# A change to a kernel

A Trainium2 kernel in raw Bass. Each change is traced through the code before it is run; then its result is given, and at the end why.

## The inputs

From the reference program:

~~~python
D_MODEL = 1024
BATCH = 1
SEQ = 1024
DEPTH = 1
D_MIX = D_MODEL
D_REC = D_MIX // 2
N_REC_BLOCKS = 8
REC_BLOCK = D_REC // N_REC_BLOCKS
CONV_WIDTH = 4
RGLRU_C = 8.0
D_ATT = D_MIX - D_REC
HEAD_DIM = 64
N_HEADS = D_ATT // HEAD_DIM
Q_BLOCK = 128
D_IN_PROJ = 2 * D_REC + 3 * D_ATT + N_HEADS
N_EXPERTS = 32
TOP_K = 4
D_EXPERT = D_MODEL
SWIGLU_LIMIT = 7.0
SWIGLU_ALPHA = 1.702
EXPERT_BLOCK = 128
EPS = 1e-6
kernel_name = "hybrid_rglru_fox_moe_layer"
_drawn_inputs = setup_inputs
def setup_inputs(seed: int = 0) -> dict:
    key = jax.random.key(seed)
    ks = jax.random.split(key, 24)
    f32 = jnp.float32
    L = DEPTH
    def nrm(k, shape, scale):
        return jax.random.normal(k, shape, f32) * scale
    a0 = jax.random.uniform(ks[9], (L, D_REC), f32, 0.9, 0.999)
    sig = a0 ** (1.0 / RGLRU_C)
    rg_lambda = jnp.log(sig) - jnp.log1p(-sig)
    return {
        "x": nrm(ks[0], (BATCH, SEQ, D_MODEL), 1.0),
        "ln1_w": 1.0 + nrm(ks[1], (L, D_MODEL), 0.02),
        "w_in": nrm(ks[2], (L, D_MODEL, D_IN_PROJ), D_MODEL ** -0.5),
        "conv_w": nrm(ks[3], (L, CONV_WIDTH, D_REC), CONV_WIDTH ** -0.5),
        "conv_b": nrm(ks[4], (L, D_REC), 0.02),
        "w_rg_a": nrm(ks[5], (L, N_REC_BLOCKS, REC_BLOCK, REC_BLOCK), REC_BLOCK ** -0.5),
        "b_rg_a": nrm(ks[6], (L, D_REC), 0.02),
        "w_rg_i": nrm(ks[7], (L, N_REC_BLOCKS, REC_BLOCK, REC_BLOCK), REC_BLOCK ** -0.5),
        "b_rg_i": nrm(ks[8], (L, D_REC), 0.02),
        "rg_lambda": rg_lambda,
        "b_forget": jax.random.uniform(ks[10], (L, N_HEADS), f32, 1.0, 4.0),
        "q_norm_w": 1.0 + nrm(ks[11], (L, HEAD_DIM), 0.02),
        "k_norm_w": 1.0 + nrm(ks[12], (L, HEAD_DIM), 0.02),
        "rec_out_norm_w": 1.0 + nrm(ks[13], (L, D_REC), 0.02),
        "attn_out_norm_w": 1.0 + nrm(ks[14], (L, D_ATT), 0.02),
        "w_out": nrm(ks[15], (L, D_MIX, D_MODEL), D_MIX ** -0.5),
        "ln2_w": 1.0 + nrm(ks[16], (L, D_MODEL), 0.02),
        "w_router": nrm(ks[17], (L, D_MODEL, N_EXPERTS), D_MODEL ** -0.5),
        "b_router": nrm(ks[18], (L, N_EXPERTS), 0.01),
        "w_gate_up": nrm(ks[19], (L, N_EXPERTS, D_MODEL, 2 * D_EXPERT), D_MODEL ** -0.5),
        "b_gate_up": nrm(ks[20], (L, N_EXPERTS, 2 * D_EXPERT), 0.02),
        "w_down": nrm(ks[21], (L, N_EXPERTS, D_EXPERT, D_MODEL), D_EXPERT ** -0.5),
        "b_down": nrm(ks[22], (L, N_EXPERTS, D_MODEL), 0.02),
    }
def setup_inputs(seed=0):
    import zlib
    import numpy as np
    out = dict(_drawn_inputs(seed))
    spreads = {}
    factors = {'b_rg_a': 4.714,
     'b_rg_i': 4.983,
     'q_norm_w': 2.759,
     'k_norm_w': 2.759,
     'b_gate_up': 6.825,
     'b_down': 7.832}
    for name, (base, spread) in spreads.items():
        noise = np.random.default_rng([zlib.crc32(name.encode()), seed]).standard_normal(out[name].shape)
        drawn = base * np.exp(spread * noise) if base else spread * noise
        out[name] = __import__('jax').numpy.asarray(drawn.astype(out[name].dtype))
    for name, factor in factors.items():
        out[name] = (out[name] * factor).astype(out[name].dtype)
    return out
~~~

## The kernel

This version passes the check below. Parts that the changes do not touch are left out, as marked.

~~~python
from contextlib import ExitStack
import concourse.bass as bass
from concourse import mybir
P = 128
D = 1024
S = 1024
T = S // P
KT = D // P
DR = 512
CT = DR // P
H, HD = 8, 64
TAPS = 4
# ... lines 13 to 18 left out
EPS = 1e-6
# ... lines 20 to 25 left out
KIB = 1024
# ... lines 27 to 30 left out
        self.eng, self.sem, self.n = eng, sem, 0
# ... lines 32 to 35 left out
def stage_a(nc, m, a):
    with ExitStack() as ctx:
        def at(name, shape, dt, off):
            return nc.alloc_sbuf_tensor_at("A_" + name, shape, dt, offset=m.base + off)
        def sem(name):
            m.done_sems.append(nc.alloc_semaphore(name="A_" + name))
            return m.done_sems[-1]
        def psum(name, shape):
            return ctx.enter_context(nc.psum_tensor("A_" + name, shape, F32))
# ... lines 45 to 62 left out
        square = at("square", [P, S], F32, o)
# ... lines 64 to 110 left out
        qk_s, sq_s, ms_mm, ms_s, rs_s, qkn_s = (sem(n) for n in ("qk_s", "sq_s", "ms_mm", "ms_s", "rs_s", "qkn_s"))
        tables, hi_s, mid_s, rest_s, rs_mm = (sem(n) for n in ("tables", "hi_s", "mid_s", "rest_s", "rs_mm"))
# ... lines 113 to 142 left out
        def _(pool):
# ... lines 144 to 152 left out
            for row, src in ((40, a.q_norm_w), (41, a.k_norm_w)):
                for half in range(2):
                    pool.dma_start(prm_rows[row:row + 1, half * HD:(half + 1) * HD], src).then_inc(prm_in, 16)
            pool.dma_start(bf[:], a.b_forget[0:1, :].to_broadcast([P, H])).then_inc(wf_in, 16)
# ... lines 157 to 189 left out
        def _(act):
            step = Chain(act, act_step)
            def split_hi(n):
                act.wait_ge(w_in_s[n % 3], 16 * (n // 3 + 1))
                if n < 16:
                    if n >= 2:
                        act.wait_ge(proj_s, n - 1)
                    act.activation(w_hi[n % 2][:], w_st[n % 3][:], ACT.Copy).then_inc(whi_s, 1)
                else:
                    if n == 16:
                        act.wait_ge(rec_s, CT)
                    act.activation(v_hi[:, :, (n - 16) * P:(n - 15) * P], w_st[n % 3][:], ACT.Copy).then_inc(whi_s, 1)
# ... lines 202 to 206 left out
            def root(t):
                act.wait_ge(rstd_pre, t + 1)
                act.activation(rstd[:, t:t + 1], ss[:, t:t + 1], ACT.Sqrt).then_inc(rstd_ok, 1)
            def h_part(g):
                half, k = g // KT, g % KT
                act.wait_ge(turned, g + 1)
                act.activation(h_hi[:, k, half * 512:(half + 1) * 512], p_g[g % 2][:, g // 2 % 2, :], ACT.Copy,
                               scale=ln1[:, k:k + 1]).then_inc(h_hi_s, 1)
# ... lines 215 to 231 left out
            def recur(c):
# ... lines 233 to 245 left out
                act.activation(rgate[:], rgate[:], ACT.Tanh, scale=decay_pos[:, c:c + 1]).then_inc(tanh_s, 1)
                act.activation(denom[:], decay[:], ACT.Square).then_inc(tanh_s, 1)
                act.wait_ge(var_s, c + 1)
                act.activation(denom[:], denom[:], ACT.Sqrt).then_inc(sqrt_s, 1)
            for n in range(16):
# ... lines 251 to 254 left out
                if n < 8 and n % 2 == 0:
# ... lines 256 to 258 left out
                    act.activation(u_pad[:, TAPS - 1:TAPS - 1 + S], pin, ACT.Copy).then_inc(u_s, 1)
                    if n == 0:
# ... lines 261 to 265 left out
                        act.activation(zexp[:, 0:CT], zabs[:, 0:CT], ACT.Exp, scale=-1.0).then_inc(lam_exp, 1)
# ... lines 267 to 274 left out
                else:
# ... lines 276 to 278 left out
                    act.activation(m.qk[:, j, :], pin, ACT.Copy).then_inc(qk_s, 1)
                    act.wait_ge(qk_s, j + 1)
                    act.activation(square[:], m.qk[:, j, :], ACT.Square).then_inc(sq_s, 1)
# ... lines 282 to 290 left out
                    if j == 1:
                        act.wait_ge(lam_abs, 2)
                        act.activation(zexp, zabs, ACT.Exp, scale=-1.0).then_inc(lam_exp, 1)
# ... lines 294 to 296 left out
                    elif j == 6:
                        act.wait_ge(rec_ms, 1)
                        act.activation(rec_rs[:], rec_rs[:], ACT.Sqrt).then_inc(rec_root, 1)
# ... lines 300 to 304 left out
            act.wait_ge(ms_s, 1)
            act.activation(rs[:], rs[:], ACT.Sqrt).then_inc(rs_s, 1)
            act.wait_ge(rs_s, 1)
            act.activation(rs_b[0:NR, :], rs[:], ACT.Copy).then_inc(hi_s, 1)
            act.wait_ge(rest_s, 1)
            act.activation(rs_b[32:32 + NR, :], rs[:], ACT.Copy).then_inc(mid_s, 1)
            act.wait_ge(c_zero, 1)
            act.wait_ge(c_s, 1)
            act.activation(m.c_b[0:H, :], c_row[:], ACT.Copy).then_inc(c_hi_s, 1)
            for t in range(T):
                act.wait_ge(v_mm, t + 1)
                act.activation(m.v[:, t, :], p_in[(t // 2) % 2][:, t % 2, :], ACT.Copy).then_inc(v_act, 1)
                if t == 0:
                    act.wait_ge(c_rest, 1)
                    act.activation(m.c_b[32:32 + H, :], c_row[:], ACT.Copy).then_inc(c_mid_s, 1)
        @block.vector
        def _(dve):
# ... lines 322 to 327 left out
            def log1p_exp(w, turn):
                e, one, diff, mask, log = (q[:, 0:w] for q in (zexp, zone, zdiff, zmask, zlog))
                dve.wait_ge(lam_exp, turn)
                dve.tensor_scalar(one, e, 1.0, None, ALU.add).then_inc(lam_one, 1)
                dve.wait_ge(lam_one, turn)
# ... lines 333 to 338 left out
                dve.wait_ge(lam_log, turn)
                step(dve.tensor_tensor(log, log, diff, ALU.mult))
                step(dve.tensor_tensor(log, log, mask, ALU.add))
            def mean(t):
                dve.wait_ge(squared, t + 1)
                step(dve.tensor_scalar(ss[:, t:t + 1], ss[:, t:t + 1], 1.0 / D, EPS, ALU.mult, ALU.add))
                dve.reciprocal(ss[:, t:t + 1], ss[:, t:t + 1]).then_inc(rstd_pre, 1)
# ... lines 346 to 381 left out
            def norm_qk(j):
                dve.wait_ge(rs_mm, j + 1)
# ... lines 384 to 386 left out
            def forget():
                dve.wait_ge(f_turned, 1)
                zz = z.rearrange("p (t h) -> p t h", h=H)
                dve.tensor_tensor(zz, p_g[1][:, 1, 0:T * H].rearrange("p (t h) -> p t h", h=H),
                                  bf[:].unsqueeze(1).to_broadcast([P, T, H]), ALU.add).then_inc(z_s, 1)
# ... lines 392 to 405 left out
            for n in range(16):
# ... lines 407 to 442 left out
                elif n == 13:
                    dve.wait_ge(rec_mm, 1)
                    step(dve.tensor_scalar(rec_rs[:], p_g[1][:].rearrange("p a b -> p (a b)"), EPS, None, ALU.add))
                    dve.reciprocal(rec_rs[:], rec_rs[:]).then_inc(rec_ms, 1)
# ... lines 447 to 457 left out
            dve.reciprocal(rs[:], rs[:]).then_inc(ms_s, 1)
# ... lines 459 to 473 left out
        def _(pe):
# ... lines 475 to 480 left out
            pe.transpose(p_g[1][:, 1, 0:50], prm_rows[0:50, :], m.ident[0:50, 0:50]).then_inc(prm_mm, 1)
            def turn(g):
                half, k = g // KT, g % KT
                pe.wait_ge(normed, 4 * half + 4)
                if g == 3:
                    pe.wait_ge(prm_s, 1)
                if g >= 4:
                    pe.wait_ge(h_lo_s, g - 3)
                for t in range(4):
                    ins = pe.transpose(p_g[g % 2][:, g // 2 % 2, t * P:(t + 1) * P],
                                       x_rows[:, 4 * half + t, k * P:(k + 1) * P], m.ident[:])
                ins.then_inc(turned, 1)
# ... lines 493 to 508 left out
            def mean_squares(j):
# ... lines 510 to 512 left out
                for g in range(QG):
                    ins = pe.matmul(p_g[0][32 * g:32 * g + NR, 0, 0:QW], m.head_cols[:, NR - 2 - 2 * j:2 * NR - 2 - 2 * j],
                                    square[:, g * QW:(g + 1) * QW], start=j == 0, stop=j == 2 * CT - 1)
                ins.then_inc(ms_mm, 1)
            def rec_squares():
                pe.wait_ge(rec_add, CT - 1)
                for half in range(2):
                    ins = pe.matmul(p_g[1][:, half, :], m.rec_ones[:], rec_all[:, half * 512:(half + 1) * 512],
                                    start=True, stop=True)
                ins.then_inc(rec_mm, 1)
            def spread_root(j):
# ... lines 524 to 531 left out
                ins.then_inc(rs_mm, 1)
            def gates(c):
# ... lines 534 to 539 left out
                for half in range(2):
                    for g, w in enumerate((wa, wi)):
                        for b in range(2):
                            r, o_ = slice(b * HD, (b + 1) * HD), (b + g) % 2 * HD
                            ins = pe.matmul(p_g[g][o_:o_ + HD, half, :], w[r, c, :],
                                            conv[c % 2][r, half * 512:(half + 1) * 512], start=True, stop=True)
                ins.then_inc(rg_mm, 1)
            for g in range(KT):
                turn(g)
            for k in range(KT):
                turn(KT + k)
# ... lines 551 to 568 left out
            for t in range(T):
                ins = pe.transpose(p_g[1][:, 1, t * H:(t + 1) * H], f_t[:, t * P:(t + 1) * P], m.ident[0:H, 0:H])
# ... lines 571 to 581 left out
            for t in range(T):
                ins = pe.transpose(p_g[1][0:H, t // 4, (t % 4) * P:(t % 4 + 1) * P], m.logf[:, t * H:(t + 1) * H],
                                   m.ident[:])
# ... lines 585 to 601 left out
def stage_b(nc, m, a):
    with ExitStack() as ctx:
        def at(name, shape, dt, off):
            return nc.alloc_sbuf_tensor_at("B_" + name, shape, dt, offset=m.base + off)
        def sem(name):
            return ctx.enter_context(nc.semaphore("B_" + name))
# ... lines 608 to 614 left out
        row_inv = at("row_inv", [P, T * H], F32, 202 * KIB + 512)
        probs_s = [at(f"probs_s{i}", [P, S // 2], F32, (160 + 2 * i) * KIB) for i in range(2)]
        square = at("square", [P, CT, 2 * P], F32, 196 * KIB)
        p_s = [ctx.enter_context(nc.psum_tensor(f"B_p_s{i}", [P, S], F32)) for i in range(2)]
        p_t = ctx.enter_context(nc.psum_tensor("B_p_t", [P, S], F32))
        p_o = [ctx.enter_context(nc.psum_tensor(f"B_p_o{i}", [P, DR], F32)) for i in range(2)]
# ... lines 621 to 627 stand in the diff
        NS = 4 * NU
        blocks = [(T - 1 - q, q) for q in range(T // 2)]
        def where(n):
            u, e = n // 4, n % 4
            return blocks[u // 4][e // 2], 2 * (u % 4) + e % 2
        def tile_of(n):
            u, e = n // 4, n % 4
            return (slim if e >= 2 else wide)[(2 * u + e % 2) % 3]
        def last_use(n):
            e, q = n % 4, 2 * (n // 4) + n % 2 - 3
            return None if q < 0 else 4 * (q // 2) + q % 2 + (2 if e >= 2 else 0)
        def turned_of(n):
            return (probs_s if n % 4 >= 2 else probs_t)[n % 2]
# ... lines 641 to 646 stand in the diff
            if h < 2:
                return [p_s[h][:, 0:512], p_s[h][:, 512:S]]
            return [p_t[:, 0:512], p_t[:, 512:S]] if h % 2 == 0 else [p_o[0][:], p_o[1][:]]
        block = ctx.enter_context(nc.Block())
        @block.sync
        def _(sp):
            for k in range(KT - 2):
                if k:
                    sp.wait_ge(wo_in, 16 * k)
                if k == 5:
                    sp.wait_ge(cs_mm, H)
                sp.dma_start(wo_raw[:, k, :], a.w_out[0, k * P:(k + 1) * P, :]).then_inc(wo_in, 16)
        @block.tensor
        def _(pe):
            def spread(h):
                if h >= 4:
                    if h - 2 in BY_DVE:
                        pe.wait_ge(cs_dve, BY_DVE[h - 2])
                    else:
                        pe.wait_ge(cs_act, BY_ACT[h - 2])
                for half, out in enumerate(spread_home(h)):
                    ins = pe.matmul(out, m.sel[:, h:h + 1].to_broadcast([3 * 32, P]),
                                    m.c_b[:, half * 512:(half + 1) * 512], start=True, stop=True)
                ins.then_inc(cs_mm, 1)
            def score_pair(n):
                i, h = where(n)
# ... lines 673 to 678 stand in the diff
                        r = slice(e * HD, (e + 1) * HD)
                        pe.matmul(p_s[e][:, c0:c1], m.qk[r, h // 2, i * P:(i + 1) * P],
                                  m.qk[r, CT + h // 2, c0:c1], start=True, stop=True)
                for e in range(2):
                    pe.matmul(p_s[e][:, L - P:L], m.ident_b[:], m.mask_b[:], start=False, stop=True,
# ... lines 684 to 714 stand in the diff
                                        turned_of(n + e)[:, b * P:(b + 1) * P], start=b == 0, stop=b == i,
                                        skip_group_check=True)
                ins.then_inc(pv_mm, 1)
            def sums(q):
# ... lines 719 to 726 stand in the diff
            pe.wait_ge(cs_dve, BY_DVE[0])
            pe.wait_ge(cs_act, BY_ACT[1])
            score_pair(0)
# ... lines 730 to 734 left out
            for u in range(NU):
                n = 4 * u
                if u + 1 < NU:
                    score_pair(n + 4)
# ... lines 739 to 752 stand in the diff
        def _(act):
            def key_rows(h):
                act.wait_ge(cs_mm, h + 1)
                for half, src in enumerate(spread_home(h)):
                    ins = act.activation(c_key[:, h, half * 512:(half + 1) * 512], src, ACT.Copy)
                ins.then_inc(cs_act, 1)
            def exps(n):
                L = P * (where(n)[0] + 1)
# ... lines 761 to 772 stand in the diff
                    act.wait_ge(sum_mm, q)
                for side in range(2):
                    act.activation(square[:, :, side * P:(side + 1) * P], m.att[:, :, rows_of(q, side)],
# ... lines 776 to 778 left out
            exps(0)
            exps(1)
            key_rows(5)
# ... lines 782 to 797 stand in the diff
                    act.activation(m.wo_hi[:, k, :], wo_raw[:, k, :], ACT.Copy).then_inc(wo_hi_s, 1)
                if u % 4 == 0 and u:
                    squares(u // 4 - 1)
            squares(T // 2 - 1)
        @block.vector
        def _(dve):
# ... lines 804 to 809 left out
            def subtract(n):
                i, h = where(n)
                L = P * (i + 1)
                dve.wait_ge(score_mm, n + 1)
                if n < 16:
                    if h in BY_DVE:
                        dve.wait_ge(cs_dve, BY_DVE[h])
# ... lines 817 to 823 stand in the diff
                dve.wait_ge(score_s, n + 1)
# ... lines 825 to 853 stand in the diff
            key_rows(4)
# ... lines 855 to 863 stand in the diff
                if u:
                    out_rows(u - 1, 1)
                keep_turned(n + 1)
# ... lines 867 to 883 stand in the diff
            return nc.alloc_sbuf_tensor_at("C_" + name, shape, dt, offset=m.base + off)
        def sem(name):
            return ctx.enter_context(nc.semaphore("C_" + name))
# ... lines 887 to 891 left out
        br_row = at("br_row", [P, E_], F32, 61 * KIB)
        h2t = [at(f"h2t{i}", [P, KT, P], F32, (96 + 4 * i) * KIB) for i in range(2)]
        x2 = [at(f"x2{i}", [P, D], F32, (104 + 4 * i) * KIB) for i in range(2)]
# ... lines 895 to 908 stand in the diff
        h2_s, h2_mm, h2t_s, log_mm, log_s = (sem(n) for n in ("h2_s", "h2_mm", "h2t_s", "log_mm", "log_s"))
        sum_out = [sem(f"sum_out{i}") for i in range(2)]
        x2_out, h2_out = [sem(f"x2_out{i}") for i in range(2)], [sem(f"h2_out{i}") for i in range(2)]
# ... lines 912 to 914 left out
        def _(sp):
            for i in range(2):
                k = KT - 2 + i
                sp.dma_start(wo_raw[:, k, :], a.w_out[0, k * P:(k + 1) * P, :]).then_inc(wo_in[i], 16)
            sp.dma_start(ln2_row[:], a.ln2_w[0:1, :].to_broadcast([P, D])).then_inc(in_s, 16)
            sp.dma_start(w_router[:], a.w_router[0].rearrange("(k p) n -> p k n", p=P)).then_inc(in_s, 16)
            sp.dma_start(br_row[:], a.b_router[0:1, :].to_broadcast([P, E_])).then_inc(in_s, 16)
# ... lines 922 to 955 left out
            step(pool.memset(m.limit[:, 0:1], float(CHUNK)))
            pool.memset(m.ones_f[:], 1.0).then_inc(tables, 1)
        @block.scalar
# ... lines 959 to 965 stand in the diff
                act.wait_ge(wo_in[i], 16)
                act.activation(m.wo_hi[:, k, :], wo_raw[:, k, :], ACT.Copy).then_inc(wo_hi_s, 1)
            for g in range(2 * CT):
                c, half = g % CT, g // CT
                r = slice(half * 512, (half + 1) * 512)
                act.wait_ge(att_n, g + 1)
                act.activation(mix_hi[:, CT + c, r], m.att[:, c, r], ACT.Copy).then_inc(mix_hi_s, 1)
            for t in range(T):
# ... lines 974 to 982 left out
                act.activation(x2_rs[:, t:t + 1], x2_ss[:, t:t + 1], ACT.Sqrt).then_inc(x2_ok, 1)
# ... lines 984 to 986 left out
                act.activation(h2t[t % 2][:, 0:4, :].rearrange("p k n -> p (k n)"), p_m[0][:], ACT.Copy).then_inc(h2t_s, 1)
                act.activation(h2t[t % 2][:, 4:8, :].rearrange("p k n -> p (k n)"), p_m[1][:], ACT.Copy).then_inc(h2t_s, 1)
        @block.vector
        def _(dve):
            step = Chain(dve, dve_step)
# ... lines 992 to 1003 stand in the diff
                        dve.wait_ge(wo_hi_s, i + 1)
                        dve.tensor_tensor(m.wo_lo[:, k, :], wo_raw[:, k, :], f32(m.wo_hi[:, k, :]),
                                          ALU.subtract).then_inc(wo_lo_s, 1)
                for c in range(CT):
                    dve.wait_ge(mix_hi_s, CT + 4 * half + c + 1)
                    dve.tensor_tensor(mix_lo[:, CT + c, r], m.att[:, c, r], f32(mix_hi[:, CT + c, r]),
                                      ALU.subtract).then_inc(mix_lo_s, 1)
            dve.wait_ge(in_s, 48)
            def logits(t):
# ... lines 1013 to 1019 left out
                step(dve.tensor_tensor(m.picked[:, q, :], m.iota_e[:].unsqueeze(1).to_broadcast([P, TOPK, E_]),
                                       m.idx_f[:, q].unsqueeze(2).to_broadcast([P, TOPK, E_]), ALU.is_equal))
                step(dve.tensor_reduce(m.chosen[:, t, :], m.picked[:, q, :].rearrange("p k e -> p e k"), AX.X, ALU.add))
                step(dve.tensor_copy(m.chosen_b[:, t, :], m.chosen[:, t, :]))
            for t in range(T):
# ... lines 1025 to 1029 left out
                dve.tensor_tensor(x2[t % 2][:], p_o[t % 2][:], x_res[t % 2][:], ALU.add).then_inc(x2_s, 1)
                dve.wait_ge(x2_sq, t + 1)
                step(dve.tensor_scalar(x2_ss[:, t:t + 1], x2_ss[:, t:t + 1], 1.0 / D, EPS, ALU.mult, ALU.add))
                dve.reciprocal(x2_ss[:, t:t + 1], x2_ss[:, t:t + 1]).then_inc(x2_pre, 1)
# ... lines 1034 to 1043 left out
        def _(pe):
            def part(t, ks):
                r = slice(t * P, (t + 1) * P)
                for half in range(2):
                    w = slice(half * 512, (half + 1) * 512)
                    for k in ks:
                        if t == 0 and k < CT:
                            pe.wait_ge(mix_lo_s, k + 1)
                        o_ = p_o[t % 2][:, w]
# ... lines 1053 to 1060 left out
            def att_part(t):
                if t == 0:
                    pe.wait_ge(wo_lo_s, 2)
                pe.wait_ge(mix_lo_s, 3 * CT if t >= 4 else 2 * CT)
                part(t, range(CT, 2 * CT)).then_inc(out_mm, 1)
            def turn(t):
                pe.wait_ge(h2_s, t + 1)
                if t:
                    pe.wait_ge(h2t_s, 2 * t)
                for k in range(KT):
                    ins = pe.transpose(p_m[k // 4][:, (k % 4) * P:(k % 4 + 1) * P], h2[t % 2][:, k * P:(k + 1) * P],
                                       m.ident[:])
                ins.then_inc(h2_mm, 1)
            def route(t):
                pe.wait_ge(h2t_s, 2 * t + 2)
                if t >= 2:
                    pe.wait_ge(log_s, t - 1)
                elif t == 0:
                    pe.wait_ge(in_s, 48)
                for k in range(KT):
# ... lines 1081 to 1086 stand in the diff
                elif t >= 2:
                    rec_part(t)
                att_part(t)
                if t:
                    turn(t - 1)
# ... lines 1092 to 1094 left out
            turn(T - 1)
            route(T - 1)
def stage_d(nc, m, a):
# ... lines 1098 to 1102 left out
    with ExitStack() as ctx:
        place = [16 * NSLOT * KIB]
        gaps = [(112 * KIB, 124 * KIB), (144 * KIB, 152 * KIB)]
        def at(name, shape, dt):
            n = 4
            for s_ in shape[1:]:
                n *= s_
            off = place[0]
            for lo, hi in gaps:
                if off < hi and off + n > lo:
                    off = hi
            place[0] = off + -(-n // 64) * 64
            assert place[0] <= 186 * KIB - 8 * KIB or off >= 181 * KIB or place[0] <= 180 * KIB
            return nc.alloc_sbuf_tensor_at("D_" + name, shape, dt, offset=m.base + off)
        def sem(name):
            return ctx.enter_context(nc.semaphore("D_" + name))
# ... lines 1119 to 1170 left out
        def _(act):
# ... lines 1172 to 1174 left out
            act.activation(m.bias[:], p_b[:, 0:24, :].rearrange("p j e -> p e j"), ACT.Copy).then_inc(bias_s, 1)
        @block.vector
        def _(dve):
            step = Chain(dve, dve_step)
            dve.tensor_tensor(ex[:], m.top8[:, :, 0:TOPK], m.top8[:, :, 0:1].to_broadcast([P, T, TOPK]),
# ... lines 1180 to 1182 left out
            step(dve.tensor_tensor(four[:], cnt[:].unsqueeze(1).to_broadcast([P, S // CHUNK, E_]),
                                   m.fulls[:].unsqueeze(2).to_broadcast([P, S // CHUNK, E_]), ALU.is_ge))
# ... lines 1185 to 1187 left out
            step(dve.tensor_tensor(over[:], rem[:].unsqueeze(1).to_broadcast([P, NV + 1, E_]),
                                   m.limit[:].unsqueeze(2).to_broadcast([P, NV + 1, E_]), ALU.is_gt))
# ... lines 1190 to 1213 left out
            step(dve.tensor_tensor(past_full[:], p_pos[:], full_rows[:].unsqueeze(1).to_broadcast([P, T, E_]), ALU.is_ge))
            step(dve.tensor_tensor(place_in[:], p_pos[:], base_full[:].unsqueeze(1).to_broadcast([P, T, E_]), ALU.add))
            step(dve.tensor_tensor(past_full[:], past_full[:], jump[:].unsqueeze(1).to_broadcast([P, T, E_]), ALU.mult))
            step(dve.tensor_tensor(place_in[:], place_in[:], past_full[:], ALU.add))
            step(dve.tensor_tensor(slot_of[:].rearrange("p (t k) e -> p t k e", k=TOPK),
                                   m.picked[:].rearrange("p (t k) e -> p t k e", k=TOPK),
                                   place_in[:].unsqueeze(2).to_broadcast([P, T, TOPK, E_]), ALU.mult))
# ... lines 1221 to 1226 left out
            for g in range(TK // GROUP):
                w = slice(GROUP * g, GROUP * (g + 1))
                dve.tensor_tensor(one_lo[:, w, :], m.iota_lo[:].unsqueeze(1).to_broadcast([P, GROUP, P]),
                                  lo_f[:, w].unsqueeze(2).to_broadcast([P, GROUP, P]), ALU.is_equal)
# ... lines 1231 to 1235 left out
            step(dve.reciprocal(esum[:], esum[:]))
# ... lines 1237 to 1252 left out
        def _(pe):
# ... lines 1254 to 1267 left out
            pe.matmul(p_eid[0:1, :], eid[:], m.ident[:], start=True, stop=True).then_inc(eid_mm, 1)
# ... lines 1269 to 1284 left out
def stage_e(nc, m, a, fast):
# ... lines 1286 to 1300 left out
    with ExitStack() as ctx:
        def at(name, shape, dt, off):
            return nc.alloc_sbuf_tensor_at(tag + "_" + name, shape, dt, offset=m.base + off)
        def sem(name):
            return ctx.enter_context(nc.semaphore(tag + "_" + name))
# ... lines 1306 to 1332 left out
        p_g, p_u, p_d, p_t = ([ctx.enter_context(nc.psum_tensor(f"{tag}_{n}{i}", [P, 2, 256], F32)) for i in range(2)]
# ... lines 1334 to 1348 left out
        def blocks(w):
# ... lines 1350 to 1480 left out
        def _(act):
            def split_hi(c):
                act.activation(w_hi[c % RI][:], staged(c % NG), ACT.Copy, scale=SW).then_inc(hi_s, 1)
# ... lines 1484 to 1490 left out
            def y_part(i, j, nb):
# ... lines 1492 to 1495 left out
                for b in range(nb):
                    ins = act.activation(y_rows[:, b, j * CW:(j + 1) * CW], p_t[j % 2][:, b, :], ACT.Copy,
                                         scale=gates[:, b:b + 1])
# ... lines 1499 to 1546 left out
        def _(dve):
# ... lines 1548 to 1575 left out
            def run():
# ... lines 1577 to 1583 left out
                def body(i, w):
# ... lines 1585 to 1631 left out
                    if fast:
                        for g in range(2 * blocks(w)):
# ... lines 1634 to 1655 left out
        def _(pe):
            def turn_rows(i, g, w, free):
# ... lines 1658 to 1660 left out
                for q in range(4):
                    k = 4 * (g % 2) + q
                    ins = pe.transpose(p_t[g % 2][:, q // 2, (q % 2) * P:(q % 2 + 1) * P],
                                       rows[:, g // 2, k * P:(k + 1) * P], m.ident[:])
                ins.then_inc(x_mm, x_step(w))
            def turn_y(i, j, w):
                nb = blocks(w)
# ... lines 1668 to 1673 left out
                for b in range(nb):
                    for h in range(2):
                        ins = pe.transpose(p_t[j % 2][:, b, h * P:(h + 1) * P],
                                           y_t[:, 2 * j + h, b * P:(b + 1) * P], m.ident[:])
                ins.then_inc(y_mm, 1)
            n_items = count(pe)
            def run():
                for g in range(NP):
                    turn_rows(0, g, CHUNK, lambda: pe.wait_ge(x_out_s, g - 1) if g >= 2 else None)
                def body(i, w):
                    def split_chunk(c, banks):
                        for h in range(2):
                            for k in range(KT):
# ... lines 1687 to 1689 left out
                                pe.matmul(o_, wh, x_hi[:, k, 0:w], start=h == 0 and k == 0, stop=False,
                                          skip_group_check=True)
                                pe.matmul(o_, wh, x_lo[:, k, 0:w], start=False, stop=False, skip_group_check=True)
                                ins = pe.matmul(o_, wl, x_hi[:, k, 0:w], start=False, stop=k == KT - 1,
                                                skip_group_check=True)
                        ins.then_inc(gu_mm, 1)
                    def whole_chunk(c, banks, x, k0=0, k1=KT):
                        for h in range(2):
                            for k in range(k0, k1):
                                ins = pe.matmul(banks[:, h, 0:w], staged(c)[:, k, h * P:(h + 1) * P], x[:, k, 0:w],
                                                start=h == 0 and k == 0, stop=k == KT - 1, skip_group_check=True)
# ... lines 1701 to 1717 left out
                    for j in range(4):
# ... lines 1719 to 1722 left out
                        if j == 0:
# ... lines 1724 to 1730 left out
                            for g in range(2, 2 * blocks(w)):
                                turn_rows(i + 1, g, w, lambda: pe.wait_ge(x_out_s, NP * (i + 1) + g - 1))
                        elif j == 1:
# ... lines 1734 to 1761 left out
def build(nc, a, stages="ABCDEF"):
# ... lines 1763 to 1765 left out
    def at(name, shape, dt, off):
        return nc.alloc_sbuf_tensor_at(name, shape, dt, offset=m.base + off)
    m.qk = at("qk", [P, 2 * CT, S], F32, 64 * KIB)
# ... lines 1769 to 1775 stand in the diff
    m.ident = at("ident", [P, P], F32, o)
    m.ident_b = at("ident_b", [P, P], BF16, o + 512)
    m.head_cols = at("head_cols", [P, 8 * CT - 2], F32, o + 768)
    m.rec_ones = at("rec_ones", [P, P], F32, o + 1280)
# ... lines 1780 to 1819 left out
    m.row_sum = at("row_sum", [P, T * H], F32, o + 2304)
# ... lines 1821 to 1860 left out
~~~

## The check

Each version is built for the chip and then run in the instruction-level simulator with its race detector on. The run must end, and the outputs must be finite and agree with the reference within bounds. A version can fail by a data race, a semaphore race, a deadlock, NaN or inf, wrong values, a read of memory that it has not written, or a refusal by the build. The simulator fills memory that was never written with NaN and refuses most reads of bytes that still belong to an earlier tile.

## Change 1, to the kernel above

~~~diff
--- before.py
+++ after.py
@@ -621,7 +621,8 @@
         cs_mm, cs_dve, cs_act = sem("cs_mm"), sem("cs_dve"), sem("cs_act")
         score_mm, score_s, neg_s, exp_s = sem("score_mm"), sem("score_s"), sem("neg_s"), sem("exp_s")
         turn_mm, turn_act, turn_dve, pv_mm = sem("turn_mm"), sem("turn_act"), sem("turn_dve"), sem("pv_mm")
-        raw_s, wo_in, wo_hi_s, wo_lo_s = sem("raw_s"), sem("wo_in"), sem("wo_hi_s"), sem("wo_lo_s")
+        wo_in, wo_hi_s, wo_lo_s = sem("wo_in"), sem("wo_hi_s"), sem("wo_lo_s")
+        norm_act, norm_dve = sem("norm_act"), sem("norm_dve")
         inv_s, out_s, sq_s, sum_mm, ms_s = sem("inv_s"), sem("out_s"), sem("sq_s"), sem("sum_mm"), sem("ms_s")
         dve_step = sem("dve_step")
         NU = T // 2 * H // 2
@@ -641,6 +642,12 @@
         def rows_of(q, side):
             i = blocks[q][side]
             return slice(i * P, (i + 1) * P)
+        def out_at(side):
+            return 2 * P * side
+        def home_of(n):
+            return p_o[1] if n % 4 >= 2 else p_t
+        def turned_no(n):
+            return n - n % 4 + (1, 3, 2, 4)[n % 4]
         BY_DVE = {0: 1, 4: 2, 6: 3}
         BY_ACT = {1: 1, 2: 2, 3: 3, 5: 4, 7: 5}
         def spread_home(h):
@@ -673,6 +680,9 @@
                 L = P * (i + 1)
                 if n:
                     pe.wait_ge(score_s, n)
+                u = n // 4
+                if n % 4 == 0 and u % 4 == 2 and u > 4:
+                    pe.wait_ge(ms_s, u // 4)
                 for c0 in range(0, L, 512):
                     c1 = min(c0 + 512, L)
                     for e in range(2):
@@ -684,31 +694,34 @@
                               skip_group_check=True).then_inc(score_mm, 1)
             def turn(n):
                 i, h = where(n)
-                pe.wait_ge(exp_s, n + 1)
-                if n:
-                    if (n - 1) % 2:
-                        pe.wait_ge(turn_dve, n // 2)
-                    else:
-                        pe.wait_ge(turn_act, (n + 1) // 2)
+                if n % 4:
+                    pe.wait_ge(norm_act, 3 * (n // 4) + n % 4)
                 else:
+                    pe.wait_ge(norm_dve, n // 4 + 1)
+                u, e = n // 4, n % 4
+                if e == 0 and u:
+                    pe.wait_ge(turn_dve, 2 * u - 1)
+                elif e == 1:
+                    pe.wait_ge(turn_act, 2 * u + 1)
+                elif e == 2 and u:
+                    pe.wait_ge(turn_dve, 2 * u)
+                elif e == 3:
+                    pe.wait_ge(turn_act, 2 * u + 2)
+                elif e == 0:
                     pe.wait_ge(cs_dve, BY_DVE[6])
+                else:
+                    pe.wait_ge(cs_act, BY_ACT[7])
                 for b in range(i + 1):
-                    ins = pe.transpose(p_t[:, b * P:(b + 1) * P], tile_of(n)[:, b * P:(b + 1) * P], m.ident[:])
+                    ins = pe.transpose(home_of(n)[:, b * P:(b + 1) * P], tile_of(n)[:, b * P:(b + 1) * P], m.ident[:])
                 ins.then_inc(turn_mm, 1)
             def weigh(u, side):
                 n, q = 4 * u + 2 * side, u // 4
                 i, h = where(n)
                 pe.wait_ge(turn_act, 2 * u + 1 + side)
                 pe.wait_ge(turn_dve, 2 * u + 1 + side)
-                pe.wait_ge(inv_s, u + 1)
-                if u:
-                    pe.wait_ge(out_s, 2 * u - 1 + side)
-                elif side == 0:
-                    pe.wait_ge(cs_act, BY_ACT[7])
-                o = 2 * P * side
-                for e in range(2):
-                    pe.matmul(p_o[0][e * HD:(e + 1) * HD, o + P:o + 2 * P],
-                              row_inv[:, n + e:n + e + 1].to_broadcast([P, HD]), m.ident[:], start=True, stop=True)
+                if u or side:
+                    pe.wait_ge(out_s, 2 * u + side)
+                o = out_at(side)
                 for b in range(i + 1):
                     for e in range(2):
                         ins = pe.matmul(p_o[0][e * HD:(e + 1) * HD, o:o + P], m.v[:, b, (h + e) * HD:(h + e + 1) * HD],
@@ -719,8 +732,10 @@
                 pe.wait_ge(sq_s, 2 * q + 2)
                 if q:
                     pe.wait_ge(ms_s, q)
-                for c in range(CT):
-                    ins = pe.matmul(p_o[1][:, 0:2 * P], m.rec_ones[:], square[:, c, :], start=c == 0, stop=c == CT - 1)
+                for side in range(2):
+                    for c in range(CT):
+                        ins = pe.matmul(p_s[0][:, 512 + side:513 + side], square[:, c, side * P:(side + 1) * P],
+                                        m.rec_ones[:, 0:1], start=c == 0, stop=c == CT - 1, skip_group_check=True)
                 ins.then_inc(sum_mm, 1)
             for h in range(4):
                 spread(h)
@@ -739,14 +754,14 @@
                 turn(n)
                 if u:
                     weigh(u - 1, 1)
+                turn(n + 2)
                 turn(n + 1)
                 if u + 1 < NU:
                     score_pair(n + 6)
-                turn(n + 2)
-                weigh(u, 0)
                 turn(n + 3)
                 if u % 4 == 1 and u > 4:
                     sums(u // 4 - 1)
+                weigh(u, 0)
             weigh(NU - 1, 1)
             sums(T // 2 - 1)
         @block.scalar
@@ -761,12 +776,17 @@
                 act.wait_ge(neg_s, n + 1)
                 act.activation(tile_of(n)[:, 0:L], tile_of(n)[:, 0:L], ACT.Exp, bias=neg_top[:, n:n + 1],
                                accum_out=m.row_sum[:, n:n + 1]).then_inc(exp_s, 1)
+            def normal(n):
+                L = P * (where(n)[0] + 1)
+                act.wait_ge(inv_s, 2 * (n // 4) + 1 + n % 4 // 2)
+                act.activation(tile_of(n)[:, 0:L], tile_of(n)[:, 0:L], ACT.Copy, scale=row_inv[:, n:n + 1]
+                               ).then_inc(norm_act, 1)
             def keep_turned(n):
                 L = P * (where(n)[0] + 1)
-                act.wait_ge(turn_mm, n + 1)
+                act.wait_ge(turn_mm, turned_no(n))
                 if n >= 4:
                     act.wait_ge(pv_mm, 2 * (n // 4) - 1 + n % 4 // 2)
-                act.activation(turned_of(n)[:, 0:L], p_t[:, 0:L], ACT.Copy).then_inc(turn_act, 1)
+                act.activation(turned_of(n)[:, 0:L], home_of(n)[:, 0:L], ACT.Copy).then_inc(turn_act, 1)
             def squares(q):
                 act.wait_ge(out_s, 8 * q + 8)
                 if q:
@@ -782,16 +802,19 @@
             key_rows(7)
             exps(2)
             exps(3)
+            normal(1)
             for u in range(NU):
                 n = 4 * u
+                normal(n + 2)
+                normal(n + 3)
                 keep_turned(n)
+                keep_turned(n + 2)
                 if u + 1 < NU:
                     exps(n + 4)
                     exps(n + 5)
-                keep_turned(n + 2)
-                if u + 1 < NU:
                     exps(n + 6)
                     exps(n + 7)
+                    normal(n + 5)
                 if u % 2 and u // 2 < KT - 2:
                     k = u // 2
                     act.wait_ge(wo_in, 16 * (k + 1))
@@ -817,7 +840,7 @@
                     else:
                         dve.wait_ge(cs_act, BY_ACT[h])
                 if last_use(n) is not None:
-                    dve.wait_ge(turn_mm, last_use(n) + 1)
+                    dve.wait_ge(turn_mm, turned_no(last_use(n)))
                 dve.tensor_tensor_reduce(out=tile_of(n)[:, 0:L], in0=p_s[n % 2][:, 0:L], in1=c_key[:, h, 0:L],
                                          scale=1.0, scalar=-3.0e38, op0=ALU.subtract, op1=ALU.max,
                                          accum_out=top[:, n:n + 1]).then_inc(score_s, 1)
@@ -825,29 +848,28 @@
                 dve.tensor_scalar(neg_top[:, n:n + 1], top[:, n:n + 1], -1.0, None, ALU.mult).then_inc(neg_s, 1)
             def keep_turned(n):
                 L = P * (where(n)[0] + 1)
-                dve.wait_ge(turn_mm, n + 1)
+                dve.wait_ge(turn_mm, turned_no(n))
                 if n >= 4:
                     dve.wait_ge(pv_mm, 2 * (n // 4) - 1 + n % 4 // 2)
-                dve.tensor_copy(turned_of(n)[:, 0:L], p_t[:, 0:L]).then_inc(turn_dve, 1)
-            def inverse(u):
-                dve.wait_ge(exp_s, 4 * u + 4)
-                dve.reciprocal(row_inv[:, 4 * u:4 * u + 4], m.row_sum[:, 4 * u:4 * u + 4]).then_inc(inv_s, 1)
+                dve.tensor_copy(turned_of(n)[:, 0:L], home_of(n)[:, 0:L]).then_inc(turn_dve, 1)
+            def inverse(n):
+                dve.wait_ge(exp_s, n + 2)
+                dve.reciprocal(row_inv[:, n:n + 2], m.row_sum[:, n:n + 2]).then_inc(inv_s, 1)
+            def normal(n):
+                L = P * (where(n)[0] + 1)
+                dve.wait_ge(inv_s, 2 * (n // 4) + 1)
+                dve.tensor_scalar(tile_of(n)[:, 0:L], tile_of(n)[:, 0:L], row_inv[:, n:n + 1], None,
+                                  ALU.mult).then_inc(norm_dve, 1)
             def out_rows(u, side):
-                o = 2 * P * side
+                o = out_at(side)
                 dve.wait_ge(pv_mm, 2 * u + 1 + side)
-                dve.tensor_copy(m.att[:, u % 4, rows_of(u // 4, side)], p_o[0][:, o:o + P]).then_inc(raw_s, 1)
-                dve.wait_ge(raw_s, 2 * u + 1 + side)
-                dve.tensor_tensor(m.att[:, u % 4, rows_of(u // 4, side)], m.att[:, u % 4, rows_of(u // 4, side)],
-                                  p_o[0][:, o + P:o + 2 * P], ALU.mult).then_inc(out_s, 1)
+                dve.tensor_copy(m.att[:, u % 4, rows_of(u // 4, side)], p_o[0][:, o:o + P]).then_inc(out_s, 1)
             def mean(q):
                 dve.wait_ge(sum_mm, q + 1)
                 for side in range(2):
-                    ins = dve.tensor_scalar(m.att_ms[:, rows_of(q, side)], p_o[1][:, side * P:(side + 1) * P], EPS, None,
-                                            ALU.add)
+                    i = blocks[q][side]
+                    ins = dve.tensor_scalar(m.att_ms[:, i:i + 1], p_s[0][:, 512 + side:513 + side], EPS, None, ALU.add)
                 ins.then_inc(ms_s, 1)
-                dve.wait_ge(ms_s, q + 1)
-                for side in range(2):
-                    step(dve.reciprocal(m.att_ms[:, rows_of(q, side)], m.att_ms[:, rows_of(q, side)]))
             key_rows(0)
             subtract(0)
             subtract(1)
@@ -855,9 +877,11 @@
             subtract(2)
             subtract(3)
             key_rows(6)
+            inverse(0)
+            normal(0)
             for u in range(NU):
                 n = 4 * u
-                inverse(u)
+                inverse(n + 2)
                 if u + 1 < NU:
                     subtract(n + 4)
                     subtract(n + 5)
@@ -867,17 +891,21 @@
                 if u + 1 < NU:
                     subtract(n + 6)
                     subtract(n + 7)
+                    inverse(n + 4)
+                    normal(n + 4)
+                keep_turned(n + 3)
+                if u % 4 == 1 and u > 4:
+                    mean(u // 4 - 1)
                 out_rows(u, 0)
-                keep_turned(n + 3)
                 if u % 2 and u // 2 < KT - 2:
                     k = u // 2
                     dve.wait_ge(wo_hi_s, k + 1)
                     dve.tensor_tensor(m.wo_lo[:, k, :], wo_raw[:, k, :], f32(m.wo_hi[:, k, :]),
                                       ALU.subtract).then_inc(wo_lo_s, 1)
-                if u % 4 == 1 and u > 4:
-                    mean(u // 4 - 1)
             out_rows(NU - 1, 1)
             mean(T // 2 - 1)
+            dve.wait_ge(ms_s, T // 2)
+            step(dve.reciprocal(m.att_ms[:], m.att_ms[:]))
 def stage_c(nc, m, a):
     with ExitStack() as ctx:
         def at(name, shape, dt, off):
@@ -895,14 +923,14 @@
         h2 = [at(f"h2{i}", [P, D], F32, (128 + 4 * i) * KIB) for i in range(2)]
         sm = at("sm", [P, 64], F32, 200 * KIB)
         x2_ss, x2_rs = (sm[:, 8 * i:8 * i + 8] for i in range(2))
-        att_rs = at("att_rs", [P, S], F32, 104 * KIB)
+        att_rs = at("att_rs", [P, T], F32, 104 * KIB)
         wo_raw = at("wo_raw", [P, KT, D], F32, 168 * KIB)
         att_w = m.prm[:, 46:50]
         p_m = [ctx.enter_context(nc.psum_tensor(f"C_p_m{i}", [P, 512], F32)) for i in range(2)]
         p_o = [ctx.enter_context(nc.psum_tensor(f"C_p_o{i}", [P, D], F32)) for i in range(2)]
         p_l = [ctx.enter_context(nc.psum_tensor(f"C_p_l{i}", [P, E_], F32)) for i in range(2)]
         in_s, x_in = sem("in_s"), [sem(f"x_in{i}") for i in range(2)]
-        att_ok, att_n = sem("att_ok"), sem("att_n")
+        att_ok, att_n, rs_mm = sem("att_ok"), sem("att_n"), sem("rs_mm")
         wo_in, wo_hi_s, wo_lo_s = [sem(f"wo_in{i}") for i in range(2)], sem("wo_hi_s"), sem("wo_lo_s")
         mix_hi_s, mix_lo_s = sem("mix_hi_s"), sem("mix_lo_s")
         out_mm, x2_s, x2_sq, x2_pre, x2_ok = (sem(n) for n in ("out_mm", "x2_s", "x2_sq", "x2_pre", "x2_ok"))
@@ -959,7 +987,8 @@
         def _(act):
             for g in range(CT):
                 act.activation(mix_hi[:, g, :], m.rec[:, g, :], ACT.Copy).then_inc(mix_hi_s, 1)
-            act.activation(att_rs[:], m.att_ms[:], ACT.Sqrt).then_inc(att_ok, 1)
+                if g == 1:
+                    act.activation(att_rs[:], m.att_ms[:], ACT.Sqrt).then_inc(att_ok, 1)
             act.wait_ge(att_ok, 1)
             for i in range(2):
                 k = KT - 2 + i
@@ -992,12 +1021,12 @@
             for c in range(CT):
                 dve.wait_ge(mix_hi_s, c + 1)
                 dve.tensor_tensor(mix_lo[:, c, :], m.rec[:, c, :], f32(mix_hi[:, c, :]), ALU.subtract).then_inc(mix_lo_s, 1)
-            dve.wait_ge(att_ok, 1)
             for half in range(2):
                 r = slice(half * 512, (half + 1) * 512)
+                dve.wait_ge(rs_mm, half + 1)
                 for c in range(CT):
                     dve.scalar_tensor_tensor(out=m.att[:, c, r], in0=m.att[:, c, r], scalar=att_w[:, c:c + 1],
-                                             in1=att_rs[:, r], op0=ALU.mult, op1=ALU.mult).then_inc(att_n, 1)
+                                             in1=p_m[half][:], op0=ALU.mult, op1=ALU.mult).then_inc(att_n, 1)
                 if half == 0:
                     for i in range(2):
                         k = KT - 2 + i
@@ -1081,6 +1110,12 @@
                     ins = pe.matmul(p_l[t % 2][:], h2t[t % 2][:, k, :], w_router[:, k, :], start=k == 0, stop=k == KT - 1)
                 ins.then_inc(log_mm, 1)
             rec_part(0)
+            pe.wait_ge(att_ok, 1)
+            for t in range(T):
+                ins = pe.matmul(p_m[t // 4][:, t % 4 * P:(t % 4 + 1) * P], att_rs[:, t:t + 1].to_broadcast([P, P]), m.ident[:],
+                                start=True, stop=True)
+                if t % 4 == 3:
+                    ins.then_inc(rs_mm, 1)
             for t in range(T):
                 if t == 0:
                     rec_part(1)
@@ -1769,7 +1804,7 @@
     m.v = at("v", [P, T, DR], F32, 96 * KIB)
     m.rec = at("rec", [P, CT, S], F32, 112 * KIB)
     m.att = at("att", [P, CT, S], F32, 32 * KIB)
-    m.att_ms = at("att_ms", [P, S], F32, 164 * KIB)
+    m.att_ms = at("att_ms", [P, T], F32, 164 * KIB)
     m.wo_hi = at("wo_hi", [P, KT, D], F32R, 136 * KIB)
     m.wo_lo = at("wo_lo", [P, KT, D], F32R, 168 * KIB)
     o = 204 * KIB
~~~

### Trace

1. Hunks in order:
 - Semaphores: `raw_s` goes; `norm_act` and `norm_dve` come.
 - Helpers: `out_at`, `home_of` (wide tiles to `p_t`, slim tiles to `p_o[1]`) and `turned_no`.
 - `score_pair`: a wait on `ms_s` under a condition on `u`.
 - `turn`: new waits and a new PSUM home.
 - `weigh`: the `row_inv` matmul goes; waits on `inv_s` and `cs_act` go.
 - `sums`: output is now two columns of `p_s[0]` at 512 and 513.
 - PE loop: the turn order is now n, n+2, n+1, n+3, and `weigh(u, 0)` is last.
 - ACT: new `normal`, changed order. DVE: `inverse` by pairs, new `normal`, one-copy `out_rows`, one-column `mean`, late reciprocal.
 - Stage C: `att_rs` is [P, T], spread by PE into `p_m`, with new `rs_mm`. Build: `att_ms` shrinks.

2. Turn numbering. PE issues n, n+2, n+1, n+3, so `turn_mm` becomes 4u+1, 4u+2, 4u+3, 4u+4. `turned_no` maps residues 0, 1, 2, 3 to 1, 3, 2, 4, which matches. For `subtract(5)`, `last_use` is 0, so the wait is 1. For `subtract(8)`, `last_use` is 1, so the wait is 3, when tile 1 has been read. For `subtract(10)`, `last_use` is 3, so the wait is 4. The reuse waits name the right transposes.

3. Are the PSUM homes free at each turn? ACT keeps n and n+2 (`turn_act` 2u+1, 2u+2); DVE keeps n+1 and n+3 (`turn_dve` 2u+1, 2u+2). Turn e=0 waits `turn_dve` 2u-1, the previous unit's `p_t` reader. e=1 waits `turn_act` 2u+1; e=2 waits `turn_dve` 2u; e=3 waits `turn_act` 2u+2. For u=0, e=0 takes `BY_DVE[6]`, the reader of spread 6 in `p_t`, and e=2 falls to `BY_ACT[7]`, the reader of spread 7 in `p_o`. Slim L is at most 512 columns, exactly one bank of `p_o[1]`. These close.

4. Does `weigh` lose protection? `pe.wait_ge(out_s, 2 * u + side)` makes every earlier `out_rows` finish before the bank of `p_o[0]` is written again. For (0,0) no `out_s` wait exists, but `turn(2)` earlier on PE has waited for `BY_ACT[7]`. The first write is covered, and the two sides never overlap in that bank.

5. Normalisation. `inv_s` runs 1 for tiles 0-1, 2 for 2-3, 3 for 4-5. ACT's `normal(2)` waits 2; `normal(5)` waits 3; DVE's `normal(4)` waits 3. `inverse(n)` waits `exp_s` n+2, so both row sums and exponentials are complete. `norm_act` is 1, 2, 3 for tiles 1, 2, 3, then 4 for tile 5; turn e≥1 waits 3u+e. DVE gives `norm_dve` u+1 for tile 4u. Each transpose reads a normalised tile.

6. First trips, looking for a cycle. PE at u=0: `score_pair(4)`, `turn(0)`, `turn(2)`, `turn(1)`, `score_pair(6)`, `turn(3)`, `weigh(0, 0)`. DVE: `inverse(2)`, subtract 4 and 5, keep 1, subtract 6 and 7, `inverse(4)`, `normal(4)`, keep 3, `out_rows(0, 0)`. ACT: normal 2 and 3, keep 0 and 2, exps 4 to 7, `normal(5)`. `subtract(5)` needs `turn(0)`, and keep 1 needs ACT keep 0; both arrive. `inverse(4)` needs `exp_s` 6, issued after ACT's keep 2. `weigh(0, 0)` has keep 3 through order only where needed: it asks `turn_dve` 1. At u=1, `weigh(0, 1)` has `turn_dve` 2 and `out_s` 1. No cycle appears here.

7. The new `ms_s` wait. Inside `score_pair(n)`, `u = n // 4`, and the wait is `if n % 4 == 0 and u % 4 == 2 and u > 4: pe.wait_ge(ms_s, u // 4)`. NU is 16. The condition holds for arguments 24, 40 and 56 (u = 6, 10, 14), with values 1, 2, 3. Argument 24 is called from the PE loop at loop u=5, where n=20: `score_pair(n + 4)`, at the top of that trip.

8. Who raises `ms_s` to 1? Its increment is `ins.then_inc(ms_s, 1)` in DVE's `mean(q)`, which begins with `dve.wait_ge(sum_mm, q + 1)`. `sum_mm` is raised by PE's `sums(q)`. The PE calls that under `if u % 4 == 1 and u > 4: sums(u // 4 - 1)`, so `sums(0)` first stands in loop u=5, after `turn(n + 3)`. That is behind `score_pair(24)` in the same PE stream.

9. Is an earlier `sums` possible? Loop u=1 satisfies `u % 4 == 1` but not `u > 4`; u=2, 3, 4 fail the modulus. So before loop 5 no `sums` is issued, and DVE's `mean(0)` likewise stands in its loop u=5. Is `ms_s` raised elsewhere? Stage A's namesake is a separate allocation. The final `dve.wait_ge(ms_s, T // 2)` wants 4, which matches exactly four `mean` calls. The unprinted lines of `squares` and `key_rows` lie around `sq_s` and `cs_dve` increments; nothing printed points to another `ms_s` source.

10. State at the stop. PE has finished loop u=4 and stands at `score_pair(24)` with `ms_s` = 0. DVE needs `score_mm` 25 for `subtract(24)` in its loop u=5, and that matmul is behind the same wait. ACT needs later turns. PE waits for `mean(0)`, which waits for `sums(0)`, which PE has not reached. The TensorE page of the Trainium skill has its queue pull only LDWEIGHTS ahead and keep MATMULs in program order, so `sums(0)` cannot overtake. The schedule does not matter.

11. Would the intended hazard lie there? `sums(0)` writes column 512 after `score_pair(26)`; the next wide pair is `score_pair(28)`, u=7, with L=896. The condition names u=6, one unit too early, so the wait precedes its own source.

12. Remaining places. In stage C, `rs_mm` reaches 1 at t=3 and 2 at t=7, matching `half + 1`; each DVE instruction has one PSUM tensor input, legal by the PSUM page. The broadcast-by-identity matmul gives each row position its root. `turn(0)` writes `p_m` after `att_part(0)` and later `h2_s`, which follow the `att` products. `att_ms` columns are indexed by block i, all eight covered. No earlier refusal or race shows.

13. Ranking: the cycle of step 10 is certain at PE loop u=5 of stage B, ahead of all of stage C. The forecast is a hang there.

Verdict before the run: it deadlocks (chance of passing: 3 in 100).

### Result

The version deadlocked.

~~~text
DeadlockException: Deadlock detected!
simulate(): machine quiescent with 25 timeline(s) still parked — deadlock:
  Core 0: PE waits for DVE, DVE waits for PE.
  The program has branches, so an instruction said to be still to come may never run.
  Core 0: PE is stuck at I-2568 (Matmult, kernel.py:690): B_ms_s (Sem120) is 0 and must be >= 1. DVE I-3908 (TensorScalarPtr, kernel.py:871) would add 1, but comes 24 instructions after I-3875, where DVE is stuck; 3 more instructions would add to it.
  Core 0: DVE is stuck at I-3875 (EventSemaphore, just before kernel.py:844): B_score_mm (Sem103) is 24 and must be >= 25. PE I-2572 (Matmult, kernel.py:693) would add 1, but comes 4 instructions after I-2568, where PE is stuck; 39 more instructions would add to it.
  Core 0: SP is stuck at I-4280 (EventSemaphore, just before kernel.py:946): 
~~~

## Trying a fix

Step 10 found this fault. PE's stop at I-2568, `B_ms_s` 0 against 1, is `score_pair(24)`; DVE's stop at I-3875, `B_score_mm` 24 against 25, is `subtract(24)`. The wait belongs at u = 7, 11, 15, the first wide pairs after each `sums`. SP's line is cut.

~~~diff
--- before.py
+++ after.py
@@ -682,5 +682,5 @@
                     pe.wait_ge(score_s, n)
                 u = n // 4
-                if n % 4 == 0 and u % 4 == 2 and u > 4:
+                if n % 4 == 0 and u % 4 == 3 and u > 4:
                     pe.wait_ge(ms_s, u // 4)
                 for c0 in range(0, L, 512):
~~~

`score_pair(28)` is issued in trip 6, after `sums(0)` and `mean(0)` of trip 5, so its wait for 1 can be met; 44 and 60 wait likewise for 2 and 3. Each still guards column 512 before it is overwritten. `score_pair(26)` already waits for `subtract(24)` and `subtract(25)`, so `sums(0)` overwrites no unread scores. The remaining risk is a fault in late stage B or in stage C, which the stop hid; none shows in the printed lines. Chance of passing: 88 in 100.

The patched version passed the check.

The run confirms the patch in the simulator; the patched version was not run on a chip. It cures the fault, since the waits for 28, 44 and 60 keep the order that the reused columns need, and it gives up no part of the change. "after each `sums`" is false for the last: `sums(T // 2 - 1)` follows the loop, and no pair comes after it. The printed lines show no other place to mend.

## Why change 1 failed

A wait can end only if neither its producer nor anything that the producer waits for stands behind it in the same engine's stream. Before the change `sums` wrote `p_o[1]`, which no `score_pair` touches, so `score_pair` needed no wait on `ms_s`; the move to `p_s[0]` made one necessary.

A chip would hang too (not run): these are real semaphore waits, and the TensorE page of the Trainium skill keeps MATMULs in program order.

The trace in hindsight. The forecast was right. Steps 7 to 10 decided it and hold. Step 11 named the unit, u = 7, at which the patched version first waits. Step 9 touched left-out lines for another source of `ms_s`; the message settles that doubt, since it has `B_ms_s` still at 0 and counts four instructions that would raise it, one named after DVE's stop and three more, which matches the four `mean` calls. The other closings, in steps 2 to 6 and 12, fit the patched version's result in the simulator. In step 12, though, `att_part(0)` follows only the first half's products, since it waits for `mix_lo_s` 8; the order for `p_m` rests on `h2_s`, whose increment stands in left-out lines.

To carry over. When a wait is added to guard a reused buffer in software-pipelined code, convert its condition on the unit into the loop trip that issues it, and check that no part of the producer chain of the awaited count stands behind the wait in that same engine's stream.
